# A change to a kernel

A Trainium2 kernel in raw Bass. Each change is traced through the code before it is run; then its result is given, and at the end why.

## The inputs

From the reference program:

~~~python
D_MODEL = 1024
BATCH = 1
SEQ = 1024
DEPTH = 1
N_MIXERS = 3
N_RET = (DEPTH + 2) // N_MIXERS
N_GDN = (DEPTH + 1) // N_MIXERS
N_SSD = DEPTH // N_MIXERS
D_FF = 4 * D_MODEL
NORM_EPS = 1e-6
CONV_K = 4
RET_HEADS = 4
RET_DK = D_MODEL // RET_HEADS
RET_DV = 2 * D_MODEL // RET_HEADS
RET_QK = RET_HEADS * RET_DK
RET_V = RET_HEADS * RET_DV
RET_IN = 2 * RET_QK + 2 * RET_V
RET_CHUNK = 128
RET_ROPE_BASE = 10000.0
GDN_QK_HEADS = 8
GDN_V_HEADS = 16
GDN_DK = 128
GDN_DV = 128
GDN_QK = GDN_QK_HEADS * GDN_DK
GDN_V = GDN_V_HEADS * GDN_DV
GDN_CONV_CH = 2 * GDN_QK + GDN_V
GDN_IN = GDN_CONV_CH + GDN_V + 2 * GDN_V_HEADS
GDN_CHUNK = 64
SSD_D_INNER = 2 * D_MODEL
SSD_HEAD_DIM = 64
SSD_HEADS = SSD_D_INNER // SSD_HEAD_DIM
SSD_GROUPS = 8
SSD_STATE = 128
SSD_CONV_CH = SSD_D_INNER + 2 * SSD_GROUPS * SSD_STATE
SSD_IN = SSD_D_INNER + SSD_CONV_CH + SSD_HEADS
SSD_CHUNK = 128
kernel_name = 'hybrid_ret_gdn_ssd_adaln_trunk'
_drawn_inputs = setup_inputs
def setup_inputs(seed: int = 0) -> dict:
    key = jax.random.key(seed)
    ks = jax.random.split(key, 26)
    def nrm(i, shape, scale):
        return jax.random.normal(ks[i], shape, jnp.float32) * scale
    return {
        'x': nrm(0, (BATCH, SEQ, D_MODEL), 1.0),
        'c': nrm(1, (BATCH, D_MODEL), 1.0),
        'ada_w': nrm(2, (DEPTH, D_MODEL, 6 * D_MODEL), 0.1 * D_MODEL ** -0.5),
        'ada_b': nrm(3, (DEPTH, 6 * D_MODEL), 0.01),
        'norm_mix_g': 1.0 + nrm(4, (DEPTH, D_MODEL), 0.02),
        'norm_mlp_g': 1.0 + nrm(5, (DEPTH, D_MODEL), 0.02),
        'mlp_w1': nrm(6, (DEPTH, D_MODEL, D_FF), D_MODEL ** -0.5),
        'mlp_w2': nrm(7, (DEPTH, D_FF, D_MODEL), D_FF ** -0.5),
        'final_norm_g': 1.0 + nrm(8, (D_MODEL,), 0.02),
        'ret_w_in': nrm(9, (N_RET, D_MODEL, RET_IN), D_MODEL ** -0.5),
        'ret_w_out': nrm(10, (N_RET, RET_V, D_MODEL), RET_V ** -0.5),
        'gdn_w_in': nrm(11, (N_GDN, D_MODEL, GDN_IN), D_MODEL ** -0.5),
        'gdn_conv_w': nrm(12, (N_GDN, CONV_K, GDN_CONV_CH), CONV_K ** -0.5),
        'gdn_A_log': jnp.log(jax.random.uniform(ks[13], (N_GDN, GDN_V_HEADS), jnp.float32, 1.0, 16.0)),
        'gdn_dt_bias': _dt_bias(ks[14], (N_GDN, GDN_V_HEADS)),
        'gdn_norm_g': 1.0 + nrm(15, (N_GDN, GDN_DV), 0.02),
        'gdn_w_out': nrm(16, (N_GDN, GDN_V, D_MODEL), GDN_V ** -0.5),
        'ssd_w_in': nrm(17, (N_SSD, D_MODEL, SSD_IN), D_MODEL ** -0.5),
        'ssd_conv_w': nrm(18, (N_SSD, CONV_K, SSD_CONV_CH), CONV_K ** -0.5),
        'ssd_conv_b': nrm(19, (N_SSD, SSD_CONV_CH), 0.01),
        'ssd_A_log': jnp.log(jax.random.uniform(ks[20], (N_SSD, SSD_HEADS), jnp.float32, 1.0, 16.0)),
        'ssd_dt_bias': _dt_bias(ks[21], (N_SSD, SSD_HEADS)),
        'ssd_D': 1.0 + nrm(22, (N_SSD, SSD_HEADS), 0.1),
        'ssd_norm_g': 1.0 + nrm(23, (N_SSD, SSD_D_INNER), 0.02),
        'ssd_w_out': nrm(24, (N_SSD, SSD_D_INNER, D_MODEL), SSD_D_INNER ** -0.5),
    }
def setup_inputs(seed=0):
    import zlib
    import numpy as np
    out = dict(_drawn_inputs(seed))
    spreads = {}
    factors = {'norm_mlp_g': 3.246, 'final_norm_g': 2.986}
    for name, (base, spread) in spreads.items():
        noise = np.random.default_rng([zlib.crc32(name.encode()), seed]).standard_normal(out[name].shape)
        drawn = base * np.exp(spread * noise) if base else spread * noise
        out[name] = __import__('jax').numpy.asarray(drawn.astype(out[name].dtype))
    for name, factor in factors.items():
        out[name] = (out[name] * factor).astype(out[name].dtype)
    return out
~~~

## The kernel

This version passes the check below. Parts that the changes do not touch are left out, as marked.

~~~python
import math
from contextlib import ExitStack
import numpy as np
import concourse.bass as bass
from concourse import mybir
F32 = mybir.dt.float32
F32R = mybir.dt.float32r
ALU = mybir.AluOpType
ACT = mybir.ActivationFunctionType
P = 128
D = 1024
T = 1024
KT = D // P
HALF = 512
HEADS = 4
DK = D // HEADS
DV = 2 * D // HEADS
FF = 4 * D
CHUNK = 256
NCHUNK = T // CHUNK
TT = T // P
UNIT = 1024
STAGE_SLOTS = 4
SPLIT_SLOTS = 6
FLOW_SLOTS = 4
BLOCKS = FF // HALF
EPS = 1e-6
C_COND, C_ADAB, C_GMIX, C_GMLP, C_GFIN, N_VEC = 0, 8, 56, 64, 72, 80
H_MASK, H_EPS, H_ZETA, H_DECAY, N_HEAD = 0, 384, 386, 388, 390
M_SH1, M_SC1, M_GT1, M_SH2, M_SC2, M_GT2 = range(0, 48, 8)
ADA_FIRST = 2 * KT
HEAD_UNITS = 12
HEAD_STREAM = HEAD_UNITS + KT
START = [("a", 1, k) for k in range(KT)] + [("w", 0, 0)] + [("a", 0, k) for k in range(KT)] + [("w", 1, 0)]
STREAM = [("w", j) for j in range(2, 10)] + [("a", k) for k in range(KT)] + [("w", j) for j in range(10, 14)]
# ... lines 36 to 57 left out
    return rope, heads.astype(np.float32), np.eye(P, dtype=np.float32)
def build(nc, xT, vec, ada, weights, rope, heads, eye, outT):
    ctx = ExitStack()
    with ctx:
        def sem(name):
            return ctx.enter_context(nc.semaphore(name))
        def sb(name, shape, dt=F32, into=ctx):
            return into.enter_context(nc.sbuf_tensor(name, shape, dt))
        ht = sb("ht", [P, 2, KT, T], F32R)
        stage = sb("stage", [P, STAGE_SLOTS, UNIT])
        wsplit = sb("wsplit", [P, SPLIT_SLOTS, 2, UNIT], F32R)
        vecs = sb("vecs", [P, N_VEC])
        mods = sb("mods", [P, 48])
        gains = sb("gains", [P, 4, KT])
        cond = sb("cond", [P, KT])
        ident = sb("ident", [P, P])
        ones = sb("ones", [P, P])
# ... lines 75 to 78 left out
        qkv = sb("qkv", [P, 8, T], into=first)
# ... lines 80 to 87 left out
        first.close()
        v = qkv[:, 4:8, :].rearrange("p a (b n) -> p (a b) n", n=DV)
        ogf = og[:, :, :].rearrange("p a n -> p (a n)")
        ada_sum = ogf[:, 0:UNIT]
        squares1 = [ogf[:, (2 + i) * UNIT:(3 + i) * UNIT] for i in range(2)]
        sums1 = ogf[:, UNIT:2 * UNIT]
        rope_tmp = [ogf[:, 2048 + i * HALF:2048 + (i + 1) * HALF] for i in range(4)]
        statef = state[:, :, :, :].rearrange("p a b n -> p (a b n)")
        diag1 = statef[:, 0:UNIT]
        later = ExitStack()
        ou = sb("ou", [P, 2, 4, T], F32R, into=later)
        x1 = sb("x1", [P, KT, T], into=later)
        ostage = sb("ostage", [P, 2, 2, DV], into=later)
        spare = sb("spare", [P, 2, HALF], into=later)
        later.close()
        rows4 = ostage[:, :, :, :].rearrange("p a b n -> p (a b) n")
        squares2 = [rows4[:, i] for i in range(2)]
        scaled2 = [rows4[:, 2 + i] for i in range(2)]
        outs = [rows4[:, i] for i in range(4)]
        relu = [spare[:, i] for i in range(2)]
        sums = [spare[:, i] for i in range(2)]
        pp = [ctx.enter_context(nc.psum_tensor(f"pp{i}", [P, HALF], F32)) for i in range(4)]
        pa = [ctx.enter_context(nc.psum_tensor(f"pa{i}", [P, HALF], F32)) for i in range(4)]
        gated_dram = nc.dram_tensor("gated_T", (HEADS, TT, P, DV), F32, kind="Internal").ap()
# ... lines 112 to 114 left out
        taken = sem("taken")
        hi_made = sem("hi_made")
        setup_done = sem("setup_done")
        cond_done = sem("cond_done")
        ada_done = sem("ada_done")
        mods_done = sem("mods_done")
        gains_done = sem("gains_done")
        squared = sem("squared")
        sq_added = sem("sq_added")
        sums_done = sem("sums_done")
        z_done, pow_done, diag_done, bc_done = sem("z_done"), sem("pow_done"), sem("diag_done"), sem("bc_done")
        scaled, ht_hi, ht_done = sem("scaled"), sem("ht_hi"), sem("ht_done")
        qk_done, qk_read, roped = sem("qk_done"), sem("qk_read"), sem("roped")
        v_done, v_read, v_unit_free = sem("v_done"), sem("v_read"), sem("v_unit_free")
        sc_done, sc_read = sem("sc_done"), sem("sc_read")
        kt_done, kt_read = sem("kt_done"), sem("kt_read")
        kv_done, state_done = sem("kv_done"), sem("state_done")
        o_done, o_squared, row_scale, o_read = sem("o_done"), sem("o_squared"), sem("row_scale"), sem("o_read")
        scale_step = sem("scale_step")
# ... lines 134 to 144 left out
        RING = 8
        block = ctx.enter_context(nc.Block())
        def head_pos(h, idx):
            return h * HEAD_STREAM + ADA_FIRST + 2 + idx
        def unit_pos(h, j):
            return h * HEAD_STREAM + ADA_FIRST + j + (KT if j in (10, 11, 12, 13) else 0)
        def out_slot(n):
            slots = [2 + i % 2 if i < KT else i % 4 for i in range(16)]
            return slots[n], slots[:n].count(slots[n])
        def panel_half(h, k, half):
            if h % 2 == 0:
                return lambda part: ou[:, part, k, half * HALF:(half + 1) * HALF]
            return lambda part: ht[:, part, 2 * k + half, HALF:T]
        def panel_part(h, part, c):
            if h % 2 == 0:
                x = ou[:, part, :, c * 256:(c + 1) * 256]
            else:
                at = HALF + (c % 2) * 256
                x = ht[:, part, c // 2::2, at:at + 256]
            return x.rearrange("p d (a t) -> p d a t", a=2)
        def later_pos(i):
            return i + ADA_FIRST + HEADS * HEAD_STREAM
        @block.sync
        def _(sp):
            def load(source, slot, p):
                sp.wait_ge(taken, p - STAGE_SLOTS + 1)
                sp.dma_start(stage[:, slot, :], source).then_inc(staged[slot], 16)
            sp.dma_start(vecs[:, :], vec).then_inc(consts_in, 16)
            sp.dma_start(ident[:, :], eye).then_inc(consts_in, 16)
            for p, (kind, a, b) in enumerate(START):
                if p == KT:
                    for k in range(KT):
                        sp.dma_start(qkv[:, k, :], xT[k]).then_inc(x_in[k], 16)
                source = weights[a] if kind == "w" else ada[a, b]
                if p < STAGE_SLOTS:
                    sp.dma_start(stage[:, p, :], source).then_inc(staged[p], 16)
                else:
                    load(source, p % STAGE_SLOTS, p)
            sp.dma_start(trig[:, :, :], rope).then_inc(trig_in, 16)
            with sp.Fori(0, HEADS) as h:
                for idx, (kind, j) in enumerate(STREAM):
                    if idx == KT:
                        sp.wait_ge(row_scale, h * TT + 1)
                        sp.dma_start(hc[:, :], heads[h]).then_inc(hc_in, 16)
                    slot = (2 + idx) % STAGE_SLOTS
                    source = weights[h * HEAD_UNITS + j] if kind == "w" else ada[h + 2, j]
                    load(source, slot, head_pos(h, idx))
            for i in range(2, 16):
                if i == 4:
                    for a in range(2):
                        sp.wait_ge(stored[a], 16 * (1 + 4 * HEADS))
                    for k in range(KT):
                        sp.dma_start(x1[:, k, :], xT[k]).then_inc(x_in[k], 16)
                load(weights[W_OUT0 + i], i % STAGE_SLOTS, later_pos(i))
            for j in range(8):
                load(weights[W_MLP0 + j], j % STAGE_SLOTS, later_pos(16 + j))
            with sp.Fori(1, BLOCKS) as b:
                for j in range(8):
                    load(weights[b * 8 + (W_MLP0 + j)], j % STAGE_SLOTS, b * 8 + later_pos(16 + j))
            for n in range(16):
                half, k = divmod(n, KT)
                slot, use = out_slot(n)
                sp.wait_ge(out_ready, n + 1)
                sp.dma_start(outT[k][:, half * HALF:(half + 1) * HALF], outs[slot]).then_inc(out_stored[slot], 16)
            for slot in range(4):
                sp.wait_ge(out_stored[slot], 16 * sum(out_slot(n)[0] == slot for n in range(16)))
        @block.gpsimd
        def _(pool):
            pool.memset(power[:, :], -0.5).then_inc(setup_done, 1)
            pool.memset(ones[:, :], 1.0).then_inc(setup_done, 1)
            pool.wait_ge(setup_done, 2)
            def norm_power(n, cols):
                pool.wait_ge(z_done, n)
                pool.tensor_tensor(rcol[:, cols], zcol[:, cols], power[:, cols], ALU.pow).then_inc(pow_done, 1)
            norm_power(1, slice(0, KT))
            with pool.Fori(0, HEADS) as h:
                for i in range(TT):
                    a = i % 2
                    pool.wait_ge(o_squared, h * TT + (RING + i + 1))
                    if i == 0:
                        pool.wait_ge(hc_in, h * 16 + 16)
                    pool.tensor_tensor(rs[:, 1, a:a + 1], rs[:, 0, a:a + 1], hc[:, H_EPS + a:H_EPS + a + 1], ALU.add)\
                        .then_inc(scale_step, 1)
                    pool.wait_ge(scale_step, h * TT + (i + 1))
                    pool.tensor_tensor(rs[:, 2, a:a + 1], rs[:, 1, a:a + 1], power[:, 0:1], ALU.pow).then_inc(row_scale, 1)
            for h in range(HEADS):
                for a in range(2):
                    pool.wait_ge(stored[a], 16 * (1 + 4 * (h + 1)))
                if h == 0:
                    pool.wait_ge(o_squared, RING + TT * HEADS)
                for c in range(4):
                    n = 4 * h + c
                    if n >= 2:
                        pool.wait_ge(o_taken, n - 1)
                    pool.dma_start(ostage[:, n % 2, :, :], gated_dram[h, 2 * c:2 * c + 2].rearrange("a p n -> p a n"))\
                        .then_inc(o_in[n % 2], 16)
            for n in range(4):
                norm_power(2 + n, slice(4 * (n % 2), 4 * (n % 2) + 4))
        @block.scalar
        def _(act):
            def split_hi(slot, split_slot, arrived):
                act.wait_ge(staged[slot], arrived)
                act.activation(wsplit[:, split_slot, 0, :], stage[:, slot, :], ACT.Copy).then_inc(hi_made, 1)
            def arrived(pos0):
                return 16 * (pos0 // STAGE_SLOTS + 1)
            def head_hi(h, j):
# ... lines 251 to 256 left out
                elif j in (10, 11, 12):
                    act.wait_ge(v_unit_free, h * 3 + (j - 9))
                else:
                    act.wait_ge(v_done, h * TT + TT)
                pos = unit_pos(0, j)
                split_hi(pos % STAGE_SLOTS, j % SPLIT_SLOTS, h * (16 * HEAD_STREAM // STAGE_SLOTS) + arrived(pos))
            def square_half(n, count):
                half, m = divmod(n % 16, KT)
                act.wait_ge(*count)
                if n >= 2:
                    act.wait_ge(sq_added, KT + n - 1)
                act.activation(squares2[n % 2], x1[:, m, half * HALF:(half + 1) * HALF], ACT.Square).then_inc(squared, 1)
            def ht_write(n, source, shift):
                half, k = divmod(n % 16, KT)
                act.wait_ge(scaled, n + 1)
                act.activation(ht[:, 0, k, half * HALF:(half + 1) * HALF], source, ACT.Identity,
                               bias=mods[:, shift + k:shift + k + 1]).then_inc(ht_hi, 1)
            act.wait_ge(consts_in, 32)
            act.activation(cond[:, :], vecs[:, C_COND:C_COND + KT], ACT.Silu).then_inc(cond_done, 1)
            for k in range(KT):
                act.wait_ge(x_in[k], 16)
                if k >= 2:
                    act.wait_ge(sq_added, k - 1)
                act.activation(squares1[k % 2], qkv[:, k, :], ACT.Square).then_inc(squared, 1)
            split_hi(0, 0, arrived(KT))
            act.wait_ge(mods_done, 2)
            for n in range(16):
                half, k = divmod(n, KT)
                ht_write(n, qkv[:, k, half * HALF:(half + 1) * HALF], M_SH1)
                if n == KT:
                    split_hi(1, 1, arrived(ADA_FIRST + 1))
            def head(h, last):
                for j in range(2, 10):
                    head_hi(h, j)
                for i in range(TT):
                    act.wait_ge(v_done, h * TT + (i + 1))
                    act.activation(v[:, i, :], pp[i % 4][:, :], ACT.Copy).then_inc(v_read, 1)
                def keys(c):
                    act.wait_ge(kt_done, h * 3 + (c + 1))
                    for a in range(2):
                        last = act.activation(kn[:, c % 2, a, :], pp[2 + c % 2][:, a * DK:(a + 1) * DK], ACT.Copy,
                                              scale=hc[:, H_ZETA + a:H_ZETA + a + 1])
                    last.then_inc(kt_read, 1)
                def square(i):
                    act.wait_ge(o_done, h * TT + (i + 1))
                    act.activation(og[:, i, :], pa[2 + i % 2][:, :], ACT.Square, accum_out=rs[:, 0, i % 2:i % 2 + 1])\
                        .then_inc(o_squared, 1)
                act.wait_ge(hc_in, h * 16 + 16)
                keys(0)
                keys(1)
                head_hi(h, 10)
                square(0)
                square(1)
                keys(2)
                head_hi(h, 11)
                square(2)
                square(3)
                head_hi(h, 12)
                square(4)
                square(5)
                head_hi(h, 13)
                square(6)
                square(7)
                def silu(i):
                    act.wait_ge(g_done, h * TT + (RING + i + 1))
                    act.activation(pp[i % 4][:, :], pp[i % 4][:, :], ACT.Silu).then_inc(silu_done, 1)
                def turned_out(i):
                    act.wait_ge(t_done, h * TT + (i + 1))
                    act.wait_ge(stored[i % 2], h * 64 + 16 * (i // 2 + 1))
                    act.activation(turned[:, i % 2, :], pa[i % 2][:, :], ACT.Copy).then_inc(t_read, 1)
                def store(i):
                    act.wait_ge(t_read, h * TT + (RING + i + 1))
                    act.dma_start(gated_dram[h, i], turned[:, i % 2, :]).then_inc(stored[i % 2], 16)
                silu(0)
                for i in range(1, TT):
                    silu(i)
                    turned_out(i - 1)
                    store(i - 1)
                    if last and 2 <= i < 6:
                        o_split_hi(i - 2)
                turned_out(TT - 1)
                store(TT - 1)
            def later_hi(i):
                if i in (2, 3):
                    act.wait_ge(g_unit_free, 3 * HEADS + i - 1)
                elif i >= 16:
                    act.wait_ge(wo_done, 56 + 2 * (i - 15))
                else:
                    act.wait_ge(wo_done, 4 * (i - 3))
                pos = later_pos(i)
                split_hi(pos % STAGE_SLOTS, i % FLOW_SLOTS, arrived(pos))
            def o_split_hi(n):
                h, c = divmod(n, 4)
                act.wait_ge(o_in[n % 2], 16 * (n // 2 + 1))
                if c == 0 and h == 1:
                    act.wait_ge(g_done, RING + TT * HEADS)
                if c == 0 and h >= 2:
                    act.wait_ge(wo_done, 16 * (h - 1))
                act.activation(panel_part(h, 0, c), ostage[:, n % 2, :, :].rearrange("p a (d t) -> p d a t", d=4),
                               ACT.Copy).then_inc(o_hi, 1)
            with act.Fori(0, HEADS - 1) as h:
                head(h, False)
            head(HEADS - 1, True)
            later_hi(2)
            later_hi(3)
            for h in range(HEADS - 1):
                for j in range(4):
                    later_hi(4 * h + 4 + j)
                    o_split_hi(4 * h + 4 + j)
            act.wait_ge(o_taken, 16)
            for n in range(16):
                if 10 <= n < 14:
                    for k in (2 * (n - 10), 2 * (n - 10) + 1):
                        ht_write(16 + k, scaled2[k % 2], M_SH2)
                square_half(n, (wo_read, 48 + n + 1))
                if n in (9, 11, 13, 15):
                    later_hi(16 + (n - 9) // 2)
            def hidden_hi(b, m, half, n):
                act.wait_ge(u_done, b * 8 + (n + 1))
                act.wait_ge(u_read, b * 8 + (RING + n - 1))
                act.activation(relu[n % 2], pp[n % 4][:, :], ACT.Relu).then_inc(relu_done, 1)
                act.wait_ge(relu_done, b * 8 + (n + 1))
                act.activation(ou[:, 0, m, half * HALF:(half + 1) * HALF], relu[n % 2], ACT.Square).then_inc(u_hi, 1)
            def mlp_hi(b, j, used=None):
                pos = later_pos(16 + j)
                if j < 4:
                    act.wait_ge(y_done, (b - 1) * 16 + 4 * (j + 1))
                else:
                    act.wait_ge(u_done, b * 8 + (used or 2 * (j - 3)))
                split_hi(pos % STAGE_SLOTS, j % FLOW_SLOTS, b * 32 + arrived(pos))
            hidden_hi(0, 0, 0, 0)
            act.wait_ge(bc_done, 4)
            hidden_hi(0, 1, 0, 1)
            for k in range(KT):
                ht_write(24 + k, scaled2[k % 2], M_SH2)
            for n in range(2, 8):
                half, m = divmod(n, 4)
                hidden_hi(0, m, half, n)
                if half:
                    mlp_hi(0, 4 + m, 4 + m + 1)
            for j in range(4):
# ... lines 398 to 414 left out
        def _(dve):
            vec_ = nc.vector
            def split_lo(slot, split_slot, made):
                dve.wait_ge(hi_made, made)
                vec_.tensor_tensor(wsplit[:, split_slot, 1, :], stage[:, slot, :], wsplit[:, split_slot, 0, :].bitcast(F32),
                                   ALU.subtract).then_inc(taken, 1)
            def head_lo(h, j):
                split_lo(unit_pos(0, j) % STAGE_SLOTS, j % SPLIT_SLOTS, h * HEAD_UNITS + (j + 1))
            def ada_step(k, slot, arrived, pos):
                dve.wait_ge(staged[slot], arrived)
                if k == 0:
                    vec_.tensor_scalar(ada_sum, stage[:, slot, :], cond[:, 0:1], None, ALU.mult).then_inc(taken, 1)
                else:
                    dve.wait_ge(taken, pos)
                    vec_.scalar_tensor_tensor(ada_sum, stage[:, slot, :], cond[:, k:k + 1], ada_sum,
                                              ALU.mult, ALU.add).then_inc(taken, 1)
            def mean_square(n, cols, bank, sums_count):
                dve.wait_ge(sums_done, sums_count)
                width = cols.stop - cols.start
                vec_.tensor_scalar(zcol[:, cols], bank[:, 0:width], 1.0 / D, EPS, ALU.mult, ALU.add).then_inc(z_done, 1)
            def diagonal(n, cols, out):
                dve.wait_ge(pow_done, n)
                width = cols.stop - cols.start
                vec_.tensor_tensor(out.rearrange("p (a t) -> p a t", t=P),
                                   ident[:, :].unsqueeze(1).to_broadcast([P, width, P]),
                                   rcol[:, cols].unsqueeze(2).to_broadcast([P, width, P]), ALU.mult).then_inc(diag_done, 1)
            def half_cols(half):
                return slice(4 * half, 4 * half + 4)
            def add_square(n):
                half, m = divmod(n % 16, KT)
                dve.wait_ge(squared, KT + n + 1)
                if m == 0:
                    vec_.tensor_copy(sums[half], squares2[n % 2]).then_inc(sq_added, 1)
                else:
                    dve.wait_ge(sq_added, KT + n)
                    vec_.tensor_tensor(sums[half], sums[half], squares2[n % 2], ALU.add).then_inc(sq_added, 1)
            def ht_lo(n, source, shift):
                half, k = divmod(n % 16, KT)
                part = slice(half * HALF, (half + 1) * HALF)
                dve.wait_ge(ht_hi, n + 1)
                vec_.scalar_tensor_tensor(ht[:, 1, k, part], source, mods[:, shift + k:shift + k + 1],
                                          ht[:, 0, k, part].bitcast(F32), ALU.add, ALU.subtract).then_inc(ht_done, 1)
            dve.wait_ge(cond_done, 1)
            for k in range(KT):
                ada_step(k, k % STAGE_SLOTS, 16 * (k // STAGE_SLOTS + 1), k)
            dve.wait_ge(ada_done, 1)
            vec_.tensor_tensor(mods[:, M_SC1:M_SC1 + KT], pp[0][:, 0:8],
                               vecs[:, C_ADAB + M_SC1:C_ADAB + M_SC1 + KT], ALU.add).then_inc(mods_done, 1)
            dve.wait_ge(mods_done, 1)
            vec_.scalar_tensor_tensor(gains[:, 0, :], mods[:, M_SC1:M_SC1 + KT], 1.0, vecs[:, C_GMIX:C_GMIX + KT],
                                      ALU.add, ALU.mult).then_inc(gains_done, 1)
            for k in range(KT):
                dve.wait_ge(squared, k + 1)
                if k == 0:
                    vec_.tensor_copy(sums1, squares1[0]).then_inc(sq_added, 1)
                else:
                    dve.wait_ge(sq_added, k)
                    vec_.tensor_tensor(sums1, sums1, squares1[k % 2], ALU.add).then_inc(sq_added, 1)
            def sh1_step(k):
                pos = KT + 1 + k
                ada_step(k, pos % STAGE_SLOTS, 16 * (pos // STAGE_SLOTS + 1), pos)
            def prescale(n):
                half, k = divmod(n, KT)
                x_part = qkv[:, k, half * HALF:(half + 1) * HALF]
                if k == 0:
                    dve.wait_ge(bc_done, half + 1)
                vec_.scalar_tensor_tensor(x_part, x_part, gains[:, 0, k:k + 1], pa[half][:, :], ALU.mult, ALU.mult)\
                    .then_inc(scaled, 1)
            split_lo(0, 0, 1)
            sh1_step(0)
            mean_square(1, slice(0, KT), pa[2], 1)
            sh1_step(1)
            sh1_step(2)
            diagonal(1, slice(0, KT), diag1)
            sh1_step(3)
            sh1_step(4)
            for k in range(5, KT):
                sh1_step(k)
                prescale(2 * k - 10)
                prescale(2 * k - 9)
            for n in range(6, 16):
                prescale(n)
            dve.wait_ge(ada_done, 2)
            vec_.tensor_tensor(mods[:, M_SH1:M_SH1 + KT], pp[1][:, 0:8],
                               vecs[:, C_ADAB + M_SH1:C_ADAB + M_SH1 + KT], ALU.add).then_inc(mods_done, 1)
            dve.wait_ge(mods_done, 2)
            for n in range(16):
                half, k = divmod(n, KT)
                ht_lo(n, qkv[:, k, half * HALF:(half + 1) * HALF], M_SH1)
                if n == KT:
                    split_lo(1, 1, 2)
            dve.wait_ge(trig_in, 16)
            def head(h, last):
                for j in range(2, 6):
                    head_lo(h, j)
                for n in range(8):
# ... lines 511 to 515 left out
                    if m % 2 == 0:
                        vec_.tensor_tensor(qkv[:, m, part], psum, cos, ALU.mult)
                        vec_.tensor_tensor(qkv[:, m + 1, part], psum, sin, ALU.mult).then_inc(qk_read, 1)
                    else:
                        t1, t2 = rope_tmp[2 * half], rope_tmp[2 * half + 1]
                        vec_.tensor_tensor(t1, psum, sin, ALU.mult)
                        vec_.tensor_tensor(t2, psum, cos, ALU.mult).then_inc(qk_read, 1)
                        dve.wait_ge(qk_read, h * 8 + (n + 1))
                        vec_.tensor_tensor(qkv[:, m - 1, part], qkv[:, m - 1, part], t1, ALU.subtract)
                        vec_.tensor_tensor(qkv[:, m, part], qkv[:, m, part], t2, ALU.add).then_inc(roped, 1)
                    if half == 1:
                        head_lo(h, 6 + m)
                for k in range(KT):
                    pos = head_pos(0, KT + k)
                    ada_step(k, pos % STAGE_SLOTS, h * (16 * HEAD_STREAM // STAGE_SLOTS) + 16 * (pos // STAGE_SLOTS + 1),
                             head_pos(h, KT + k))
                dve.wait_ge(ada_done, h + 3)
                vec_.tensor_tensor(mods[:, bass.ds(h * 8 + 16, 8)], pa[2][:, 0:8],
                                   vecs[:, bass.ds(h * 8 + (C_ADAB + 16), 8)], ALU.add).then_inc(mods_done, 1)
                def scores(c):
                    dve.wait_ge(sc_done, h * NCHUNK + (c + 1))
                    vec_.tensor_tensor(sc[:, c % 2, :], pa[c % 2][:, 0:384], hc[:, H_MASK:H_MASK + 384], ALU.mult)\
                        .then_inc(sc_read, 1)
# ... lines 539 to 549 left out
                def normalise(i):
                    dve.wait_ge(row_scale, h * TT + (i + 2))
                    vec_.tensor_scalar(og[:, i, :], pa[2 + i % 2][:, :], rs[:, 2, i % 2:i % 2 + 1], math.sqrt(DV),
                                       ALU.mult, ALU.mult)\
                        .then_inc(o_read, 1)
# ... lines 555 to 575 left out
                for i in range(TT):
                    dve.wait_ge(silu_done, h * TT + (i + 1))
                    vec_.tensor_tensor(og[:, i, :], og[:, i, :], pp[i % 4][:, :], ALU.mult).then_inc(gated, 1)
                    if last and 2 <= i < 6:
                        o_split_lo(i - 2)
            def o_split_lo(n):
                h, c = divmod(n, 4)
                dve.wait_ge(o_hi, n + 1)
                vec_.tensor_tensor(panel_part(h, 1, c), ostage[:, n % 2, :, :].rearrange("p a (d t) -> p d a t", d=4),
                                   panel_part(h, 0, c).bitcast(F32), ALU.subtract).then_inc(o_taken, 1)
            with dve.Fori(0, HEADS - 1) as h:
                head(h, False)
            head(HEADS - 1, True)
            dve.wait_ge(mods_done, 6)
            vec_.tensor_scalar(gains[:, 1, :], mods[:, M_GT1:M_GT1 + KT], 1.0, None, ALU.add)
            vec_.tensor_scalar(gains[:, 2, :], mods[:, M_GT2:M_GT2 + KT], 1.0, None, ALU.add)
            vec_.scalar_tensor_tensor(gains[:, 3, :], mods[:, M_SC2:M_SC2 + KT], 1.0, vecs[:, C_GMLP:C_GMLP + KT],
                                      ALU.add, ALU.mult).then_inc(gains_done, 1)
            dve.wait_ge(gains_done, 2)
            def later_lo(i):
                split_lo(later_pos(i) % STAGE_SLOTS, i % FLOW_SLOTS, W_OUT0 + i + 1)
            def residual(m, half, psum, gate, read):
                part = slice(half * HALF, (half + 1) * HALF)
                vec_.scalar_tensor_tensor(x1[:, m, part], psum[:, :], gains[:, gate, m:m + 1], x1[:, m, part],
                                          ALU.mult, ALU.add).then_inc(read, 1)
            later_lo(2)
            later_lo(3)
            for h in range(HEADS - 1):
                for j in range(4):
# ... lines 605 to 611 left out
                    o_split_lo(4 * h + 4 + j)
            def scale(n):
                half, k = divmod(n, KT)
                if k == 0:
                    dve.wait_ge(bc_done, 2 + half + 1)
                if n >= 2:
                    dve.wait_ge(ht_done, 16 + n - 1)
                vec_.scalar_tensor_tensor(scaled2[n % 2], x1[:, k, half * HALF:(half + 1) * HALF],
                                          gains[:, 3, k:k + 1], pa[half][:, :], ALU.mult, ALU.mult).then_inc(scaled, 1)
            for n in range(16):
                half, m = divmod(n, KT)
                if n:
                    add_square(n - 1)
                if n == 9:
                    mean_square(2, half_cols(0), pa[2], 2)
                    diagonal(2, half_cols(0), sums[0])
                if 10 <= n < 14:
                    for k in (2 * (n - 10), 2 * (n - 10) + 1):
                        scale(k)
                        if k:
                            ht_lo(16 + k - 1, scaled2[(k - 1) % 2], M_SH2)
                if n == 14:
                    ht_lo(16 + 7, scaled2[1], M_SH2)
                dve.wait_ge(wo_done, 48 + n + 1)
                residual(m, half, pp[n % 4], 1, wo_read)
                if n in (9, 11, 13, 15):
                    later_lo(16 + (n - 9) // 2)
            add_square(15)
            def hidden_lo(b, m, half, n):
                psum = pp[n % 4][:, :]
                part = slice(half * HALF, (half + 1) * HALF)
                dve.wait_ge(relu_done, b * 8 + (n + 1))
                vec_.scalar_tensor_tensor(psum, psum, 0.0, relu[n % 2], ALU.max, ALU.mult).then_inc(u_sq, 1)
                dve.wait_ge(u_hi, b * 8 + (n + 1))
                dve.wait_ge(u_sq, b * 8 + (n + 1))
                vec_.tensor_tensor(ou[:, 1, m, part], psum, ou[:, 0, m, part].bitcast(F32), ALU.subtract).then_inc(u_read, 1)
            def mlp_lo(b, j):
                split_lo(later_pos(16 + j) % STAGE_SLOTS, j % FLOW_SLOTS, b * 8 + (W_MLP0 + j + 1))
            def outputs(b):
                for g in range(16):
                    m, half = divmod(g, 2)
                    dve.wait_ge(y_done, b * 16 + (g + 1))
                    residual(m, half, pa[g % 4], 2, y_read)
                    if g % 4 == 3:
                        mlp_lo(b + 1, g // 4)
            mean_square(3, half_cols(1), pa[3], 3)
            hidden_lo(0, 0, 0, 0)
            diagonal(3, half_cols(1), sums[1])
            hidden_lo(0, 1, 0, 1)
            for n in range(KT, 16):
                scale(n)
                if n > KT:
                    ht_lo(16 + n - 1, scaled2[(n - 1) % 2], M_SH2)
            ht_lo(31, scaled2[1], M_SH2)
            for n in range(2, 8):
                half, m = divmod(n, 4)
                hidden_lo(0, m, half, n)
                if half:
# ... lines 670 to 683 left out
            def final(n):
                half, k = divmod(n, KT)
                slot, use = out_slot(n)
                if k == 0:
                    dve.wait_ge(bc_done, 4 + half + 1)
                if use:
                    dve.wait_ge(out_stored[slot], 16 * use)
                vec_.scalar_tensor_tensor(outs[slot], x1[:, k, half * HALF:(half + 1) * HALF],
                                          vecs[:, C_GFIN + k:C_GFIN + k + 1], pp[half][:, :], ALU.mult, ALU.mult)\
                    .then_inc(out_ready, 1)
            for n in range(16):
                half, m = divmod(n, KT)
                if n:
                    add_square(16 + n - 1)
                if n == 9:
                    mean_square(4, half_cols(0), pp[2], 4)
                    diagonal(4, half_cols(0), sums[0])
                if 10 <= n < 14:
                    final(2 * (n - 10))
                    final(2 * (n - 10) + 1)
                dve.wait_ge(y_done, 16 * (BLOCKS - 1) + n + 1)
                residual(m, half, pa[n % 4], 2, y_read)
            add_square(31)
            mean_square(5, half_cols(1), pp[3], 5)
            diagonal(5, half_cols(1), sums[1])
            for n in range(KT, 16):
                final(n)
        @block.tensor
        def _(pe):
            mm = nc.tensor.matmul
            def product(out, stationary, moving, start, stop):
                mm(out, stationary(0), moving(0), start=start, stop=False)
                mm(out, stationary(0), moving(1), start=False, stop=False)
                return mm(out, stationary(1), moving(0), start=False, stop=stop)
            def by_feature(slot, tile):
                return lambda part: wsplit[:, slot, part, tile * P:(tile + 1) * P]
            def half_of(x, k, half):
                return lambda part: x[:, part, k, half * HALF:(half + 1) * HALF]
            def token_sums(sq, columns, bank, first, last):
                for j in range(columns):
                    done = mm(bank[:, j:j + 1], sq[:, j * P:(j + 1) * P], ones[:, 0:1],
                              start=first and j == 0, stop=last, skip_group_check=True)
                done.then_inc(sums_done, 1)
            def broadcast(bank, diag):
                mm(bank[:, :], ones[:, :], diag, start=True, stop=True).then_inc(bc_done, 1)
            def ada_total(bank, column, acc):
                for m in range(KT):
                    last = mm(bank[:, column + m:column + m + 1], acc[:, m * P:(m + 1) * P], ones[:, 0:1],
                              start=True, stop=True)
                last.then_inc(ada_done, 1)
            pe.sem_inc(g_unit_free, 3)
            pe.sem_inc(g_done, RING)
# ... lines 736 to 739 left out
            pe.sem_inc(row_scale, 1)
            pe.sem_inc(stored[0], 16)
            pe.sem_inc(stored[1], 16)
            pe.sem_inc(u_read, RING)
            pe.sem_inc(y_read, 4)
            pe.wait_ge(setup_done, 2)
            pe.wait_ge(taken, KT)
            ada_total(pp[0], 0, ada_sum)
            pe.wait_ge(sq_added, KT)
            token_sums(sums1, TT, pa[2], True, True)
            pe.wait_ge(diag_done, 1)
            for half in range(2):
                broadcast(pa[half], diag1[:, half * HALF:(half + 1) * HALF])
            pe.wait_ge(taken, 2 * KT + 1)
            ada_total(pp[1], 0, ada_sum)
            def head(h):
                for m in range(4):
                    pe.wait_ge(taken, unit_pos(h, m) + 1)
                    for half in range(2):
                        n = 2 * m + half
                        if n < 4:
                            pe.wait_ge(gated, h * TT + (5 + n))
                        else:
                            pe.wait_ge(qk_read, h * TT + (n - 3))
                        for k in range(KT):
# ... lines 765 to 768 left out
                def token_panel(i, first_unit, free):
                    for k in range(KT):
                        u, slot = divmod(k, 2)[0], (first_unit + k // 2) % SPLIT_SLOTS
                        last = product(pp[i % 4][:, :], lambda part: ht[:, part, k, i * P:(i + 1) * P],
                                       lambda part: wsplit[:, slot, part, (k % 2) * DV:(k % 2 + 1) * DV], k == 0, k == KT - 1)
                        if i == TT - 1 and k in (1, 3, 5):
                            last.then_inc(free, 1)
                    return last
# ... lines 777 to 821 left out
                def outputs(i):
                    c, par = divmod(i, 2)
                    pe.wait_ge(o_read, h * TT + (i + 1))
                    if i == 0:
                        pe.wait_ge(mods_done, h + 3)
                    pe.wait_ge(sc_read, h * NCHUNK + (c + 1))
                    bank = pa[2 + par][:, :]
# ... lines 829 to 873 left out
            for h in range(HEADS):
                for g in range(16):
# ... lines 876 to 888 left out
                    if h == 3 and g == 8:
                        pe.wait_ge(sq_added, 2 * KT)
                        token_sums(sums[0], 4, pa[2], True, True)
                    if h == 3 and g == 9:
# ... lines 893 to 904 left out
            def second(b, m, half, n, ks, wait):
                for k in ks:
                    if wait:
                        pe.wait_ge(u_read, b * 8 + (RING + 2 * k + half + 1))
                    last = product(pa[n % 4][:, :], by_feature(m // 2, (m % 2) * 4 + k), half_of(ou, k, half), k == 0, k == 3)
                return last
            def outputs(b, order, after=None):
                for n, (m, half) in enumerate(order):
# ... lines 913 to 915 left out
                    if n < 4:
                        second(b, m, half, n, range(3), True)
                        if n == 3:
                            for n2, (m2, half2) in enumerate(order[:4]):
                                second(b, m2, half2, n2, [3], True).then_inc(y_done, 1)
                    else:
                        second(b, m, half, n, range(4), n == KT).then_inc(y_done, 1)
# ... lines 923 to 926 left out
            for n in range(8):
                half, m = divmod(n, 4)
                hidden(0, m, half, n, half == 0)
                if n == 0:
                    pe.wait_ge(sq_added, KT + 16)
                    token_sums(sums[1], 4, pa[3], True, True)
                if n == 1:
# ... lines 934 to 945 left out
            def final_norm(n):
                if n == 8:
                    pe.wait_ge(sq_added, KT + 16 + KT)
                    token_sums(sums[0], 4, pp[2], True, True)
                if n == 9:
                    pe.wait_ge(diag_done, 4)
                    broadcast(pp[0], sums[0])
            outputs(BLOCKS - 1, by_half, final_norm)
            pe.wait_ge(sq_added, KT + 32)
            token_sums(sums[1], 4, pp[3], True, True)
            pe.wait_ge(diag_done, 5)
            broadcast(pp[1], sums[1])
def kernel(**inputs):
# ... lines 959 to 963 left out
    def columns(a):
        return a.reshape(-1, P).T
    def rows(a):
        return a.reshape(-1, P, a.shape[-1])
# ... lines 968 to 979 left out
    def panel(w):
        r = w.reshape(4, P, 4, 2, P).transpose(2, 1, 3, 0, 4)
        return [r[j].reshape(P, UNIT) for j in range(4)]
# ... lines 983 to 1000 left out
    args = [nc.dram_tensor(name, a.shape, _mybir.dt.from_np(a.dtype), kind="ExternalInput").ap() for name, a in arrays.items()]
    out = nc.dram_tensor("outT", (KT, P, T), _mybir.dt.float32, kind="ExternalOutput").ap()
# ... lines 1003 to 1006 left out
~~~

## The check

Each version is built for the chip and then run in the instruction-level simulator with its race detector on. The run must end, and the outputs must be finite and agree with the reference within bounds. A version can fail by a data race, a semaphore race, a deadlock, NaN or inf, wrong values, a read of memory that it has not written, or a refusal by the build. The simulator fills memory that was never written with NaN and refuses most reads of bytes that still belong to an earlier tile.

## Change 1, to the kernel above

~~~diff
--- before.py
+++ after.py
@@ -94,6 +94,7 @@
         rope_tmp = [ogf[:, 2048 + i * HALF:2048 + (i + 1) * HALF] for i in range(4)]
         statef = state[:, :, :, :].rearrange("p a b n -> p (a b n)")
         diag1 = statef[:, 0:UNIT]
+        rms_half = statef[:, UNIT:UNIT + HALF]
         later = ExitStack()
         ou = sb("ou", [P, 2, 4, T], F32R, into=later)
         x1 = sb("x1", [P, KT, T], into=later)
@@ -124,6 +125,9 @@
         sums_done = sem("sums_done")
         z_done, pow_done, diag_done, bc_done = sem("z_done"), sem("pow_done"), sem("diag_done"), sem("bc_done")
         scaled, ht_hi, ht_done = sem("scaled"), sem("ht_hi"), sem("ht_done")
+        gained = sem("gained")
+        rms_copied = sem("rms_copied")
+        scaled_2 = sem("scaled_2")
         qk_done, qk_read, roped = sem("qk_done"), sem("qk_read"), sem("roped")
         v_done, v_read, v_unit_free = sem("v_done"), sem("v_read"), sem("v_unit_free")
         sc_done, sc_read = sem("sc_done"), sem("sc_read")
@@ -217,6 +221,11 @@
                 pool.wait_ge(z_done, n)
                 pool.tensor_tensor(rcol[:, cols], zcol[:, cols], power[:, cols], ALU.pow).then_inc(pow_done, 1)
             norm_power(1, slice(0, KT))
+            pool.wait_ge(rms_copied, 1)
+            for k in range(KT):
+                x_part = qkv[:, k, HALF:T]
+                pool.wait_ge(gained, k + 1)
+                pool.tensor_tensor(x_part, x_part, rms_half, ALU.mult).then_inc(scaled_2, 1)
             with pool.Fori(0, HEADS) as h:
                 for i in range(TT):
                     a = i % 2
@@ -238,8 +247,20 @@
                         pool.wait_ge(o_taken, n - 1)
                     pool.dma_start(ostage[:, n % 2, :, :], gated_dram[h, 2 * c:2 * c + 2].rearrange("a p n -> p a n"))\
                         .then_inc(o_in[n % 2], 16)
-            for n in range(4):
-                norm_power(2 + n, slice(4 * (n % 2), 4 * (n % 2) + 4))
+            def add_square(n):
+                half, m = divmod(n % 16, KT)
+                pool.wait_ge(squared, KT + n + 1)
+                if m == 0:
+                    pool.tensor_copy(sums[half], squares2[n % 2]).then_inc(sq_added, 1)
+                else:
+                    pool.wait_ge(sq_added, KT + n)
+                    pool.tensor_tensor(sums[half], sums[half], squares2[n % 2], ALU.add).then_inc(sq_added, 1)
+            for norm in range(2):
+                for n in range(16):
+                    add_square(16 * norm + n)
+                    if n == KT:
+                        norm_power(2 + 2 * norm, slice(0, 4))
+                norm_power(3 + 2 * norm, slice(4, 8))
         @block.scalar
         def _(act):
             def split_hi(slot, split_slot, arrived):
@@ -266,9 +287,9 @@
                 if n >= 2:
                     act.wait_ge(sq_added, KT + n - 1)
                 act.activation(squares2[n % 2], x1[:, m, half * HALF:(half + 1) * HALF], ACT.Square).then_inc(squared, 1)
-            def ht_write(n, source, shift):
+            def ht_write(n, source, shift, ready):
                 half, k = divmod(n % 16, KT)
-                act.wait_ge(scaled, n + 1)
+                act.wait_ge(*ready)
                 act.activation(ht[:, 0, k, half * HALF:(half + 1) * HALF], source, ACT.Identity,
                                bias=mods[:, shift + k:shift + k + 1]).then_inc(ht_hi, 1)
             act.wait_ge(consts_in, 32)
@@ -279,10 +300,16 @@
                     act.wait_ge(sq_added, k - 1)
                 act.activation(squares1[k % 2], qkv[:, k, :], ACT.Square).then_inc(squared, 1)
             split_hi(0, 0, arrived(KT))
+            act.wait_ge(gains_done, 1)
+            for k in range(KT):
+                act.activation(qkv[:, k, HALF:T], qkv[:, k, HALF:T], ACT.Copy, scale=gains[:, 0, k:k + 1]).then_inc(gained, 1)
+            act.wait_ge(bc_done, 2)
+            act.activation(rms_half, pa[1][:, :], ACT.Copy).then_inc(rms_copied, 1)
             act.wait_ge(mods_done, 2)
             for n in range(16):
                 half, k = divmod(n, KT)
-                ht_write(n, qkv[:, k, half * HALF:(half + 1) * HALF], M_SH1)
+                ht_write(n, qkv[:, k, half * HALF:(half + 1) * HALF], M_SH1,
+                         (scaled_2, k + 1) if half else (scaled, k + 1))
                 if n == KT:
                     split_hi(1, 1, arrived(ADA_FIRST + 1))
             def head(h, last):
@@ -367,10 +394,10 @@
             for n in range(16):
                 if 10 <= n < 14:
                     for k in (2 * (n - 10), 2 * (n - 10) + 1):
-                        ht_write(16 + k, scaled2[k % 2], M_SH2)
+                        ht_write(16 + k, scaled2[k % 2], M_SH2, (scaled, KT + k + 1))
                 square_half(n, (wo_read, 48 + n + 1))
-                if n in (9, 11, 13, 15):
-                    later_hi(16 + (n - 9) // 2)
+                if n == 9:
+                    later_hi(16)
             def hidden_hi(b, m, half, n):
                 act.wait_ge(u_done, b * 8 + (n + 1))
                 act.wait_ge(u_read, b * 8 + (RING + n - 1))
@@ -384,11 +411,14 @@
                 else:
                     act.wait_ge(u_done, b * 8 + (used or 2 * (j - 3)))
                 split_hi(pos % STAGE_SLOTS, j % FLOW_SLOTS, b * 32 + arrived(pos))
+            later_hi(17)
             hidden_hi(0, 0, 0, 0)
+            later_hi(18)
+            later_hi(19)
             act.wait_ge(bc_done, 4)
             hidden_hi(0, 1, 0, 1)
             for k in range(KT):
-                ht_write(24 + k, scaled2[k % 2], M_SH2)
+                ht_write(24 + k, scaled2[k % 2], M_SH2, (scaled, 2 * KT + k + 1))
             for n in range(2, 8):
                 half, m = divmod(n, 4)
                 hidden_hi(0, m, half, n)
@@ -440,14 +470,6 @@
                                    rcol[:, cols].unsqueeze(2).to_broadcast([P, width, P]), ALU.mult).then_inc(diag_done, 1)
             def half_cols(half):
                 return slice(4 * half, 4 * half + 4)
-            def add_square(n):
-                half, m = divmod(n % 16, KT)
-                dve.wait_ge(squared, KT + n + 1)
-                if m == 0:
-                    vec_.tensor_copy(sums[half], squares2[n % 2]).then_inc(sq_added, 1)
-                else:
-                    dve.wait_ge(sq_added, KT + n)
-                    vec_.tensor_tensor(sums[half], sums[half], squares2[n % 2], ALU.add).then_inc(sq_added, 1)
             def ht_lo(n, source, shift):
                 half, k = divmod(n % 16, KT)
                 part = slice(half * HALF, (half + 1) * HALF)
@@ -457,12 +479,6 @@
             dve.wait_ge(cond_done, 1)
             for k in range(KT):
                 ada_step(k, k % STAGE_SLOTS, 16 * (k // STAGE_SLOTS + 1), k)
-            dve.wait_ge(ada_done, 1)
-            vec_.tensor_tensor(mods[:, M_SC1:M_SC1 + KT], pp[0][:, 0:8],
-                               vecs[:, C_ADAB + M_SC1:C_ADAB + M_SC1 + KT], ALU.add).then_inc(mods_done, 1)
-            dve.wait_ge(mods_done, 1)
-            vec_.scalar_tensor_tensor(gains[:, 0, :], mods[:, M_SC1:M_SC1 + KT], 1.0, vecs[:, C_GMIX:C_GMIX + KT],
-                                      ALU.add, ALU.mult).then_inc(gains_done, 1)
             for k in range(KT):
                 dve.wait_ge(squared, k + 1)
                 if k == 0:
@@ -470,6 +486,12 @@
                 else:
                     dve.wait_ge(sq_added, k)
                     vec_.tensor_tensor(sums1, sums1, squares1[k % 2], ALU.add).then_inc(sq_added, 1)
+            dve.wait_ge(ada_done, 1)
+            vec_.tensor_tensor(mods[:, M_SC1:M_SC1 + KT], pp[0][:, 0:8],
+                               vecs[:, C_ADAB + M_SC1:C_ADAB + M_SC1 + KT], ALU.add).then_inc(mods_done, 1)
+            dve.wait_ge(mods_done, 1)
+            vec_.scalar_tensor_tensor(gains[:, 0, :], mods[:, M_SC1:M_SC1 + KT], 1.0, vecs[:, C_GMIX:C_GMIX + KT],
+                                      ALU.add, ALU.mult).then_inc(gains_done, 1)
             def sh1_step(k):
                 pos = KT + 1 + k
                 ada_step(k, pos % STAGE_SLOTS, 16 * (pos // STAGE_SLOTS + 1), pos)
@@ -480,20 +502,17 @@
                     dve.wait_ge(bc_done, half + 1)
                 vec_.scalar_tensor_tensor(x_part, x_part, gains[:, 0, k:k + 1], pa[half][:, :], ALU.mult, ALU.mult)\
                     .then_inc(scaled, 1)
+            mean_square(1, slice(0, KT), pa[2], 1)
+            sh1_step(0)
+            sh1_step(1)
+            diagonal(1, slice(0, KT), diag1)
+            sh1_step(2)
             split_lo(0, 0, 1)
-            sh1_step(0)
-            mean_square(1, slice(0, KT), pa[2], 1)
-            sh1_step(1)
-            sh1_step(2)
-            diagonal(1, slice(0, KT), diag1)
-            sh1_step(3)
-            sh1_step(4)
-            for k in range(5, KT):
+            for k in range(3, KT):
                 sh1_step(k)
-                prescale(2 * k - 10)
-                prescale(2 * k - 9)
-            for n in range(6, 16):
-                prescale(n)
+                if k >= 4:
+                    prescale(2 * k - 8)
+                    prescale(2 * k - 7)
             dve.wait_ge(ada_done, 2)
             vec_.tensor_tensor(mods[:, M_SH1:M_SH1 + KT], pp[1][:, 0:8],
                                vecs[:, C_ADAB + M_SH1:C_ADAB + M_SH1 + KT], ALU.add).then_inc(mods_done, 1)
@@ -620,8 +639,6 @@
                                           gains[:, 3, k:k + 1], pa[half][:, :], ALU.mult, ALU.mult).then_inc(scaled, 1)
             for n in range(16):
                 half, m = divmod(n, KT)
-                if n:
-                    add_square(n - 1)
                 if n == 9:
                     mean_square(2, half_cols(0), pa[2], 2)
                     diagonal(2, half_cols(0), sums[0])
@@ -634,9 +651,8 @@
                     ht_lo(16 + 7, scaled2[1], M_SH2)
                 dve.wait_ge(wo_done, 48 + n + 1)
                 residual(m, half, pp[n % 4], 1, wo_read)
-                if n in (9, 11, 13, 15):
-                    later_lo(16 + (n - 9) // 2)
-            add_square(15)
+                if n == 9:
+                    later_lo(16)
             def hidden_lo(b, m, half, n):
                 psum = pp[n % 4][:, :]
                 part = slice(half * HALF, (half + 1) * HALF)
@@ -654,8 +670,11 @@
                     residual(m, half, pa[g % 4], 2, y_read)
                     if g % 4 == 3:
                         mlp_lo(b + 1, g // 4)
+            later_lo(17)
             mean_square(3, half_cols(1), pa[3], 3)
             hidden_lo(0, 0, 0, 0)
+            later_lo(18)
+            later_lo(19)
             diagonal(3, half_cols(1), sums[1])
             hidden_lo(0, 1, 0, 1)
             for n in range(KT, 16):
@@ -693,8 +712,6 @@
                     .then_inc(out_ready, 1)
             for n in range(16):
                 half, m = divmod(n, KT)
-                if n:
-                    add_square(16 + n - 1)
                 if n == 9:
                     mean_square(4, half_cols(0), pp[2], 4)
                     diagonal(4, half_cols(0), sums[0])
@@ -703,7 +720,6 @@
                     final(2 * (n - 10) + 1)
                 dve.wait_ge(y_done, 16 * (BLOCKS - 1) + n + 1)
                 residual(m, half, pa[n % 4], 2, y_read)
-            add_square(31)
             mean_square(5, half_cols(1), pp[3], 5)
             diagonal(5, half_cols(1), sums[1])
             for n in range(KT, 16):
@@ -743,13 +759,19 @@
             pe.sem_inc(u_read, RING)
             pe.sem_inc(y_read, 4)
             pe.wait_ge(setup_done, 2)
+            def keep_warm(n):
+                for _ in range(n):
+                    mm(pa[3][:, 0:P], ones[:, :], ones[:, :], start=True, stop=True)
             pe.wait_ge(taken, KT)
             ada_total(pp[0], 0, ada_sum)
+            keep_warm(30)
             pe.wait_ge(sq_added, KT)
             token_sums(sums1, TT, pa[2], True, True)
+            keep_warm(8)
             pe.wait_ge(diag_done, 1)
             for half in range(2):
                 broadcast(pa[half], diag1[:, half * HALF:(half + 1) * HALF])
+            keep_warm(30)
             pe.wait_ge(taken, 2 * KT + 1)
             ada_total(pp[1], 0, ada_sum)
             def head(h):
~~~

### Trace

1. The hunks, in order.
 - `rms_half` is a new name for `statef[:, UNIT:UNIT + HALF]`.
 - New semaphores are `gained`, `rms_copied` and `scaled_2`.
 - Pool multiplies `qkv[:, k, HALF:T]` by `rms_half` for eight k, after `norm_power(1, ...)`.
 - Pool takes over `add_square` (`sums`, `squares2`, `sq_added`) and interleaves it with `norm_power` 2 to 5.
 - Scalar: `ht_write` takes a `ready` pair; eight in-place Copies scale `qkv`; one Copy goes from `pa[1]` to `rms_half`.
 - Scalar: `later_hi(17)` to `(19)` move later, around `hidden_hi(0, 0, 0, 0)`.
 - Vector: `add_square` is removed; the scale-1 modulation and `gains[:, 0]` move behind the `sums1` loop.
 - Vector: `mean_square`, the `sh1_step` calls, `diagonal` and `split_lo(0, 0, 1)` are reordered; `prescale` covers n = 0 to 7 only.
 - Vector: `later_lo(17)` to `(19)` move to match.
 - Tensor: `keep_warm` writes `pa[3][:, 0:P]` in three places.

2. `rms_half`: who writes it before Pool reads it? ACT does, with `act.activation(rms_half, pa[1][:, :], ACT.Copy).then_inc(rms_copied, 1)`, and Pool has `pool.wait_ge(rms_copied, 1)`. `diag1` is `statef[:, 0:UNIT]`, so the two ranges are disjoint. The declaration of `state` is in a left-out part. All of Pool's operands are SBUF; `pa[1]` is read by ACT, which the Trainium skill's PSUM page allows, while it forbids GpSimd there.

3. In-place scaling of `qkv[:, k, HALF:T]`. ACT itself did the squares of the same rows earlier, its first wait is `act.wait_ge(gains_done, 1)`, and Pool waits `gained` at k + 1. Then `ht_write` waits `(scaled_2, k + 1)` for half 1. For n = 8, k = 0, the wait is `scaled_2` >= 1; for n = 15 it is 8. Vector's `ht_lo` waits `ht_hi`, so it follows. These rows are closed.

4. Counts of `scaled`. `prescale` now increments it 8 times. `scale(0)` makes it 9, and `ht_write(16, ...)` waits `KT + 0 + 1` = 9. `scale(8)` makes 17, and `ht_write(24, ...)` waits `2 * KT + 0 + 1` = 17. The numbers agree.

5. `prescale` loop: k = 4 gives n = 0 and 1, k = 7 gives 6 and 7. All are half 0, so `bc_done` >= 1 and `pa[0]` are right.

6. The new order in Vector's first phase, with `taken` counted. The first loop runs `ada_step(k, ..., k)` for k = 0 to 7, each with `.then_inc(taken, 1)`: `taken` = 8. No printed line in the moved `gains` block or the `sums1` loop touches `taken`. Next in the changed code stand, in program order:
 `mean_square(1, slice(0, KT), pa[2], 1)`, `sh1_step(0)`, `sh1_step(1)`, `diagonal(...)`, `sh1_step(2)`, `split_lo(0, 0, 1)`.

7. `sh1_step(0)`: `pos = KT + 1 + k` = 9, slot 1, and arrival 16 * (9 // 4 + 1) = 48. The load of position 9 needs `taken` >= 6, which holds. k is 0, so there is no `taken` wait; the step increments `taken` to 9.

8. `sh1_step(1)`: `pos` = 10, slot 2, arrival 48. The load of position 10 needs `taken` >= 7, which holds. Since k is not 0, the step executes `dve.wait_ge(taken, pos)`, that is `taken` >= 10. The value is 9. In the old order `split_lo(0, 0, 1)` ran before `sh1_step(0)` and supplied the ninth increment, so the value here was 10.

9. Could another increment supply the missing count? The printed increments of `taken` are in `split_lo` and `ada_step`, both on Vector. `split_lo(0, 0, 1)` comes three calls after the blocked `sh1_step(1)` in the same queue, so it cannot run. Tensor's preset lines 736 to 739 are left out. A preset of `taken` there would let `pe.wait_ge(taken, KT)` pass before the eighth `ada_step` in the passing version, and would let `dve.wait_ge(taken, pos)` stop ordering the accumulations on `ada_sum`; the exact counts used everywhere show a start at zero. So the wait has no incrementer.

10. What stops behind it. Vector never reaches `diagonal(1, ...)`, so `diag_done` stays 0 and Tensor stops at `pe.wait_ge(diag_done, 1)` after its second `keep_warm`. `bc_done` stays 0, so ACT stops at `act.wait_ge(bc_done, 2)`. Pool stops at `pool.wait_ge(rms_copied, 1)`. SP can issue position 12, needing `taken` >= 9, and then stops at position 13, needing 10. Every engine waits.

11. A second consequence of the order: position 12 uses slot 0, where unit 8 (`("w", 0, 0)`) lies. Its load waits only `taken` >= 9, which `sh1_step(0)` now satisfies. Is ACT's `split_hi(0, 0, ...)` read of `stage[:, 0, :]` ordered before that DMA? The chain to `sh1_step(0)` runs through `squared`, `sq_added` and `sums_done`, all from instructions ahead of `split_hi` on ACT; `hi_made` is not in it. So the DMA write is unordered with ACT's read. In time ACT issues that read directly after its last square, well ahead of the DMA, which waits for the last adds, the token sums, the mean and one step.

12. `keep_warm`: `ones` is set before, through `pe.wait_ge(setup_done, 2)`. `pa[3]` has no other printed reader in this phase, the output is 128 fp32 columns, and each matmul starts and stops its own group. Closed.

13. Pool's `add_square`: n = 0 waits `squared` >= 9, n = 7 brings `sq_added` to 16, which Tensor's `pe.wait_ge(sq_added, 2 * KT)` needs. Pool then does n = 8 (`squared` >= 17, after `residual` of n = 8) and `norm_power(2)`; Vector's `mean_square(2)` at n = 9 gives `z_done` 2. No cycle shows. ACT's reuse wait `sq_added` >= `KT + n - 1` means that add n - 2 is finished. `outs[0]` and `outs[1]` share memory with `squares2`, but `final(8)` follows `mean_square(5, ...)`, which follows `sq_added` >= 40.

14. The moved `later` units keep the order 16, 17, 18, 19 on both engines. `later_hi(18)` comes after `hidden_hi(0, 0, 0, 0)`, which needs only the first hidden product; the unit that each product waits for is in the left-out `hidden`.

15. Weighing. The wait of step 8 is met on every schedule: `taken` is 9, 10 is required, and the supplier stands later in the same queue. The unordered slot 0 reload of step 11 is a real second fault and could be reported as a data race just before the stop, if the detector judges by ordering rather than by time. The certain fault ranks first, so the forecast is a deadlock in the norm phase, before any head starts.

Verdict before the run: it deadlocks (chance of passing: 2 in 100).

### Result

The version failed with a data race.

~~~text
RaceCondition: Single-core race (core 0)
WRITE(stage) without proper synchronization with prior op READ(stage) which is Activation instruction #10, but this WRITE is only synchronized with Activation instructions through #9. The current op is SDMA packets on HWDGE queue of SP (qSPDynamicHW) engines 0,1,2,3,4,5,6,7,8,9,10,11,12,13,14,15 (#22 on engine 0).
Prior Instruction I-749 : ACT Activation wait:S[staged0]>=48 out=[dt.float32r@wsplit_set:[[12288, 128], [1, 1024]]] in=[dt.float32@stage_set:[[4096, 128], [1, 1024]], 0, 1, 0] func=ActivationFunctionType.Copy  update:S[hi_made]++1
Current Instruction I-83 :  SP DMACopy wait:S[taken]>=9 out=[dt.float32@stage_set:[[4096, 128], [1, 1024]]] in=[dt.float32@ada_set+393216:[[1024, 128], [1, 1024]]] queue=qSPDynamicHW mode=Copy oob_is_err=True cce_op=AluOpType.bypass single_packet=False ant_dge_precooked=True  update:S[staged0]+=16
~~~

## Trying a fix

Step 11 found this race: Activation #10 is `split_hi(0, 0, ...)` reading slot 0, and I-83 is position 12's reload on `taken` >= 9. `split_lo(0, 0, 1)` must supply that ninth count, before `sh1_step(0)`; this also cures step 8. `mean_square` may stay first.

~~~diff
--- before.py
+++ after.py
@@ -504,9 +504,9 @@
                     .then_inc(scaled, 1)
             mean_square(1, slice(0, KT), pa[2], 1)
+            split_lo(0, 0, 1)
             sh1_step(0)
             sh1_step(1)
             diagonal(1, slice(0, KT), diag1)
             sh1_step(2)
-            split_lo(0, 0, 1)
             for k in range(3, KT):
                 sh1_step(k)
~~~

The ninth `taken` now follows `hi_made` >= 1, so the reload of slot 0 follows both reads of unit 8, and `sh1_step(1)` finds its 10. The split cannot block: ACT issues it before waiting for `gains_done`, and its load needs only `taken` >= 5. The remaining risk is a fault hidden behind this early stop, in the left-out uses of `state`, in Pool's `add_square`, or in the moved later units, though their printed counts agree. Chance of passing: 85 in 100.

The patched version passed the check.

The run confirms that `split_lo(0, 0, 1)` ahead of `sh1_step(0)` clears the race, and no later fault shows in the check; the patched version was not run on a chip. The patch cures the fault and keeps `mean_square` first. It gives up only the deferral of that split behind `sh1_step(0)`, `sh1_step(1)`, `diagonal` and `sh1_step(2)`. No run tested the other hunks alone.

## Why change 1 failed

The rule comes from the code: `taken` counts positions, and SP's `load` frees a slot by that count alone, so the increments must come in position order. Before the change the ninth stood behind `hi_made` and Vector's own read of the slot.

On a chip the same order also starves `sh1_step(1)`, which needs `taken` >= 10 with 9 reached and the supplier later in Vector's queue: a hang by the code, not run, since the race was reported first.

The trace in hindsight. Step 15 went wrong: "The certain fault ranks first". Both faults had been found, but the ranking left open whether the detector judges by ordering or by time, and so took the race as less certain than the hang. The printed code gave the sequence: `taken` = 9 frees the load of position 12, while the stop is known only when every engine is blocked. Step 11 had already shown that `hi_made` is not in the chain, so the DMA was unordered on every schedule; its remark that ACT reads well ahead in time does not help against a detector that judges by synchronization, and the message shows that it does. The race was as certain as the hang, and was reported before it.

The counts in steps 6 to 10 hold on recount, though step 9 infers the zero start of `taken`.

To carry over. When a slot's consumer is moved behind others that increment the same counting semaphore, check which increment now releases each reload, and whether it follows that slot's readers. If the same move also starves a later wait, the released DMA can be reported as a race before the hang.
